# A change to a kernel

A Trainium2 kernel in Tile. Each change is traced through the code before it is run; then its result is given, and at the end why.

## The inputs

From the reference program:

~~~python
D_MODEL = 1024
BATCH = 1
SEQ = 512
DEPTH = 2
GRID_W = 64
CTX_LEN = 256
HEAD_DIM = 64
CONV_W = 512
CONV_K = 31
NA_HEADS = 8
NA_W = NA_HEADS * HEAD_DIM
NA_KH_MAX = 8
NA_KW = 16
NA_QCW = 16
NA_KCW = 32
NA_NCB = GRID_W // NA_QCW
GQA_Q_HEADS = 8
GQA_KV_HEADS = 2
GQA_Q_W = GQA_Q_HEADS * HEAD_DIM
GQA_KV_W = GQA_KV_HEADS * HEAD_DIM
Q_BLOCK = 128
N_BRANCH = 3
FFN_HIDDEN = ((8 * D_MODEL + 767) // 768) * 256
ROPE_THETA = 10000.0
EPS = 1e-6
NEG = -1e30
IN_SPLITS = (2 * CONV_W, NA_W, NA_W, NA_W, GQA_Q_W, GQA_KV_W, GQA_KV_W, N_BRANCH * D_MODEL)
IN_WIDTH = sum(IN_SPLITS)
kernel_name = "hybrid_conv_natten_gqa_diffusion_trunk"
_drawn_inputs = setup_inputs
def setup_inputs(seed: int = 0) -> dict:
    key = jax.random.key(seed)
    ks = jax.random.split(key, 23)
    L, D = DEPTH, D_MODEL
    def nrm(k, shape, s):
        return jax.random.normal(k, shape, jnp.float32) * s
    return {
        "x": nrm(ks[0], (BATCH, SEQ, D), 1.0),
        "c": nrm(ks[1], (BATCH, D), 1.0),
        "ctx": nrm(ks[2], (BATCH, CTX_LEN, D), 1.0),
        "c_ctx": nrm(ks[3], (D,), 1.0),
        "w_mod": nrm(ks[4], (L, D, 6 * D), 0.5 * D ** -0.5),
        "b_mod": nrm(ks[5], (L, 6 * D), 0.01),
        "norm1_g": 1.0 + nrm(ks[6], (L, D), 0.05),
        "norm2_g": 1.0 + nrm(ks[7], (L, D), 0.05),
        "w_in": nrm(ks[8], (L, D, IN_WIDTH), D ** -0.5),
        "conv_w": nrm(ks[9], (L, CONV_K, CONV_W), CONV_K ** -0.5),
        "conv_b": nrm(ks[10], (L, CONV_W), 0.01),
        "conv_ln_g": 1.0 + nrm(ks[11], (L, CONV_W), 0.05),
        "conv_ln_b": nrm(ks[12], (L, CONV_W), 0.01),
        "w_conv_out": nrm(ks[13], (L, CONV_W, D), CONV_W ** -0.5),
        "na_rpb": nrm(ks[14], (L, NA_HEADS, 2 * NA_KH_MAX - 1, 2 * NA_KW - 1), 0.1),
        "w_na_out": nrm(ks[15], (L, NA_W, D), NA_W ** -0.5),
        "q_norm_g": 1.0 + nrm(ks[16], (L, HEAD_DIM), 0.05),
        "k_norm_g": 1.0 + nrm(ks[17], (L, HEAD_DIM), 0.05),
        "w_gqa_out": nrm(ks[18], (L, GQA_Q_W, D), GQA_Q_W ** -0.5),
        "w_out": nrm(ks[19], (L, D, D), D ** -0.5),
        "w_ffn_in": nrm(ks[20], (L, D, 2 * FFN_HIDDEN), D ** -0.5),
        "w_ffn_out": nrm(ks[21], (L, FFN_HIDDEN, D), FFN_HIDDEN ** -0.5),
        "final_g": 1.0 + nrm(ks[22], (D,), 0.05),
    }
def setup_inputs(seed=0):
    import zlib
    import numpy as np
    out = dict(_drawn_inputs(seed))
    spreads = {}
    factors = {'b_mod': 4.298,
     'norm1_g': 6.256,
     'conv_b': 8.0,
     'conv_ln_g': 6.424,
     'conv_ln_b': 8.0,
     'na_rpb': 8.0,
     'q_norm_g': 8.0,
     'k_norm_g': 8.0}
    for name, (base, spread) in spreads.items():
        noise = np.random.default_rng([zlib.crc32(name.encode()), seed]).standard_normal(out[name].shape)
        drawn = base * np.exp(spread * noise) if base else spread * noise
        out[name] = __import__('jax').numpy.asarray(drawn.astype(out[name].dtype))
    for name, factor in factors.items():
        out[name] = (out[name] * factor).astype(out[name].dtype)
    return out
~~~

## The kernel

This version passes the check below. Parts that the changes do not touch are left out, as marked.

~~~python
from contextlib import ExitStack
import concourse.bass as bass
import concourse.tile as tile
from concourse import mybir
from concourse._compat import with_exitstack
from concourse.masks import make_identity
F32 = mybir.dt.float32
F32R = mybir.dt.float32r
AF = mybir.ActivationFunctionType
ALU = mybir.AluOpType
AX = mybir.AxisListType
PSUM = bass.MemoryType.PSUM
DRAM = bass.MemoryType.DRAM
PE = mybir.EngineType.PE
SP = mybir.EngineType.SP
P = 128
DEPTH = 2
D = 1024
KT = D // P
SEQ = 512
CTX = 256
TOK = SEQ + CTX
EPS = 1e-6
NEG = -1e30
NPRE = 3
SKEW = 3
NHID = 22
# ... lines 28 to 34 stand in the diff
NVEC = V_FINAL + 8
def f32(ap):
    return ap.bitcast(F32)
@with_exitstack
def trunk(es: ExitStack, tc: tile.TileContext, xin, cvec, vecs, gq, rope, wmod_s, wmod_r, w_in, w_gqa,
          rpb, w_br, w_out, w_fi, w_fo, out):
    nc = tc.nc
    act, dve, pool, pe, dma = nc.scalar, nc.vector, nc.gpsimd, nc.tensor, nc.sync
    cp = es.enter_context(tc.tile_pool(name="const", bufs=1))
    mp = es.enter_context(tc.tile_pool(name="main", bufs=1))
    dp = es.enter_context(tc.tile_pool(name="spill", bufs=1, space=DRAM))
    pp = es.enter_context(tc.tile_pool(name="psum", bufs=1, space=PSUM))
    NU = TUNE["nu"]
    def unit(name, dt=F32):
        return mp.tile([P, TOK], dt, tag="u", bufs=NU, name=name)
    def wide(name, dt=F32):
        return mp.tile([P, 816], dt, tag="U", bufs=6, name=name)
    def small(name, n):
        return mp.tile([P, n], F32, tag="sm%d" % n, bufs=8, name=name)
    PS_BUFS = dict(zip(("mm", "s", "t", "o"), TUNE["ps"]))
    def psum(tag, name):
        return pp.tile([P, 512], F32, tag=tag, bufs=PS_BUFS[tag], name=name)
    turn = [0]
    def psum_any(name):
        turn[0] += 1
        return psum(("mm", "s", "mm", "s", "s")[turn[0] % 5], name)
# ... lines 61 to 66 left out
    cT = cp.tile([P, KT, 2], F32, name="cT")
    dma.dma_start(cT, cvec)
    vec = cp.tile([P, NVEC], F32, name="vec")
    dma.dma_start(vec, vecs)
    cs = cp.tile([P, KT, 2], F32, name="cs")
    cth = cp.tile([P, KT, 2], F32, name="cth")
    act.activation(cth, cT, AF.Tanh, scale=0.5)
    dve.tensor_scalar(cth, cth, 0.5, 0.5, ALU.mult, ALU.add)
    dve.tensor_mul(cs, cth, cT)
    cs4 = cp.tile([P, KT, 4], F32R, name="cs4")
    dve.tensor_copy(cs4[:, :, 0:2], cs)
    dve.tensor_sub(cs4[:, :, 2:4], cs, f32(cs4[:, :, 0:2]))
    cs0 = cp.tile([P, KT, 4], F32, name="cs0")
# ... lines 80 to 83 left out
    mods = [cp.tile([P, 48, 2], F32, name="mods%d" % l) for l in range(DEPTH)]
    scl1 = [cp.tile([P, KT, 2], F32, name="scl1_%d" % l) for l in range(DEPTH)]
    scl2 = [cp.tile([P, KT, 2], F32, name="scl2_%d" % l) for l in range(DEPTH)]
# ... lines 87 to 90 left out
    xd = dp.tile([KT, P, TOK], F32, name="xd")
# ... lines 92 to 97 left out
    def load_w(src, n):
        raw = mp.tile([P, 1024], F32, tag="wraw", bufs=TUNE["rb"], name="wraw")
        dma.dma_start(raw[:, :n], src)
        hi = mp.tile([P, 1024], F32R, tag="whi", bufs=TUNE["wb"], name="whi")
        lo = mp.tile([P, 1024], F32R, tag="wlo", bufs=TUNE["wb"], name="wlo")
        act.copy(hi[:, :n], raw[:, :n])
        last_lo[0] = dve.tensor_sub(lo[:, :n], raw[:, :n], f32(hi[:, :n])).ins
        return hi, lo
    def load_wk(src, k):
        hi, lo = load_w(src, k * P)
        return (hi[:, :k * P].rearrange("p (k f) -> p k f", k=k),
                lo[:, :k * P].rearrange("p (k f) -> p k f", k=k))
    def group_steps(ps, wk, ah, al, c0, c1):
        n = len(ah)
        i = 0
        for k in range(n):
            for w, a in ((wk[0], ah), (wk[0], al), (wk[1], ah)):
                pe.matmul(ps[:, :c1 - c0], w[:, k, :], a[k][:, c0:c1], start=i == 0, stop=i == 3 * n - 1)
                i += 1
            yield 3 * (c1 - c0)
    def drain(steps):
        for _ in steps:
            pass
    def group(*args):
        drain(group_steps(*args))
    def mods_start(sp, blk):
        st = {}
        def load(kk):
            raw = sp.tile([P, 1024], F32, tag="sraw", bufs=6, name="sraw")
            dma.dma_start(raw, wmod_s[blk, kk])
            st[kk] = [(cs0, raw)]
            if kk % 2 == 1:
                hi = sp.tile([P, 1024], F32R, tag="shi", bufs=3, name="shi")
                lo = sp.tile([P, 1024], F32R, tag="slo", bufs=3, name="slo")
                act.copy(hi, raw)
                dve.tensor_sub(lo, raw, f32(hi))
                st[kk] = [(cs4, hi), (cs4, lo)]
        def mul(kk):
            if kk == 0:
                st["ps"] = psum("mm", "mps")
            for i in range(2):
                k = kk * 2 + i
                for j, (c, w) in enumerate(st[kk]):
                    pe.matmul(st["ps"][0:4, :], c[:, k, :], w[:, i * 512:i * 512 + 512],
                              start=k + j == 0, stop=k == KT - 1 and j == 1)
        def fin():
            row = sp.tile([4, 512], F32, tag="srow", bufs=2, name="srow")
            act.copy(row, st["ps"][0:4, :])
            po = psum("t", "mpo")
# ... lines 147 to 157 left out
    def mods_rest(rp, l, blk, nv=2, on_pool=False):
        st = {}
        def piece(k):
            raw = rp.tile([P, 512], F32, tag="mraw", bufs=2, name="mraw")
            dma.dma_start(raw, wmod_r[l, blk, k])
            if k == 0:
                st["a"] = mp.tile([P, 2, 512], F32, tag="macc", bufs=1, name="macc")
            a = st["a"]
            for v in range(nv):
                c = cs[:, k, v:v + 1]
                if on_pool:
                    if k == 0:
                        pool.tensor_scalar(a[:, v, :], raw, c, 1.0, ALU.mult, ALU.mult)
                    else:
                        t = rp.tile([P, 512], F32, tag="mtmp", bufs=1, name="mtmp")
                        pool.tensor_scalar(t, raw, c, 1.0, ALU.mult, ALU.mult)
                        pool.tensor_add(a[:, v, :], a[:, v, :], t)
                elif k == 0:
                    dve.tensor_scalar(a[:, v, :], raw, c, None, ALU.mult)
                else:
                    dve.scalar_tensor_tensor(a[:, v, :], raw, c, a[:, v, :], ALU.mult, ALU.add)
        def fin():
            ps = psum("t", "mps")
            a = st["a"]
# ... lines 182 to 186 left out
            dve.tensor_tensor(mods[l][:, f0:f0 + 4, 0:nv],
                              ps[:, 0:8].rearrange("p (i v) -> p i v", v=2)[:, :, 0:nv],
                              lv(l, V_BM + f0, 4).unsqueeze(2).broadcast_to([P, 4, nv]), ALU.add)
        return [lambda k=k: piece(k) for k in range(KT)] + [None, None, fin]
    def make_scale(dst, l, goff, m0, nv=2):
        for v in range(nv):
            dve.scalar_tensor_tensor(dst[:, :, v], mods[l][:, m0:m0 + 8, v], 1.0, lv(l, goff, 8),
                                     ALU.add, ALU.mult)
    def col_power(acc, offs, scale, name):
        n = len(offs)
        ps = psum("t", "ss")
        for j, o in enumerate(offs):
            pe.matmul(ps[:, j:j + 1], acc[:, o:o + P], ones[:, 0:1], start=True, stop=True)
        return power(ps, n, scale, name)
    def power(ps, n, scale, name):
        v = small(name + "v", 24)
        dve.tensor_scalar(v[:, :n], ps[:, :n], scale, EPS, ALU.mult, ALU.add)
# ... lines 204 to 206 left out
    def bcast_diag(r, n):
        dg = unit("dg")
        dve.tensor_tensor(dg[:, :n * P].rearrange("p (n t) -> p n t", t=P),
                          ident.unsqueeze(1).broadcast_to([P, n, P]),
                          r[:, :n].unsqueeze(2).broadcast_to([P, n, P]), ALU.mult)
        return dg
    def bcast_mm(dg, n, tag, name):
        res = []
        for c0 in range(0, n * P, 512):
            c1 = min(c0 + 512, n * P)
            ps = psum(tag, name)
            pe.matmul(ps[:, :c1 - c0], ones, dg[:, c0:c1], start=True, stop=True)
            res.append((ps, c0, c1))
        return res
    def bcast_cols(r, n, tag, name):
        return bcast_mm(bcast_diag(r, n), n, tag, name)
    def square_acc(xt, acc, f, c0, c1):
        if f == 0:
            act.activation(acc[:, c0:c1], xt[:, c0:c1], AF.Square)
        else:
# ... lines 227 to 261 stand in the diff
          tc.manual_schedule(engines={PE, SP, mybir.EngineType.DVE, mybir.EngineType.Activation,
                                      mybir.EngineType.Pool})):
        acc = unit("acc")
        xts = []
        blks = [mods_start(sp, blk) for blk in (0, 2, 1, 3)]
        def load_x(f):
            xt = unit("x0")
            dma.dma_start(xt, xin[f])
            square_acc(xt, acc, f, 0, TOK)
            xts.append(xt)
        rb = unit("rb")
        st = {}
        def r_part(i):
            if i == 0:
                st["r"] = col_power(acc, [j * P for j in range(TOK // P)], 1.0 / D, "n")
            elif i == 1:
                st["dg"] = bcast_diag(st["r"], TOK // P)
            else:
                for ps, c0, c1 in bcast_mm(st["dg"], TOK // P, "s", "nbc"):
                    act.copy(rb[:, c0:c1], ps[:, :c1 - c0])
        xr = {}
        H = [], []
        def xr_part(k, eng):
            xr[k] = unit("xr")
            eng.tensor_mul(xr[k], xts[k], rb)
        def norm_part(k):
            h, lo = unit("hh", F32R), unit("hl", F32R)
            t = xr[k]
            for c0, c1, v in BOTH:
                sc, sh = scl1[0][:, k, v:v + 1], mods[0][:, k, v:v + 1]
                if v == 0:
                    dve.tensor_scalar(t[:, c0:c1], t[:, c0:c1], sc, sh, ALU.mult, ALU.add)
                else:
                    act.activation(t[:, c0:c1], t[:, c0:c1], AF.Identity, bias=sh, scale=sc)
            act.copy(h, t)
            dve.tensor_sub(lo, t, f32(h))
            H[0].append(h)
            H[1].append(lo)
        kv0 = [psum(q, "gq") for q in ("mm", "s", "s", "mm", "mm", "o")]
        def kv_part(k0):
            for k in range(k0, k0 + 4):
                wh, wl = w2_first[k // 4]
                o = (k % 4) * 256
                for t, ps in enumerate(kv0):
                    for i, (a, w) in enumerate(((H[0][k], wh), (H[0][k], wl), (H[1][k], wh))):
                        pe.matmul(ps[:, :256], a[:, t * P:(t + 1) * P], w[:, o:o + 256],
                                  start=k + i == 0, stop=k == KT - 1 and i == 2)
        order = ("x0 x1 x2 x3 x4 x5 x6 x7 s0 s1 s2 s3 t0 t1 r0 t2 t3 s4 s5 t4 f0 r1 t5 r2 p0 p2 p4 p6 d1 s6 s7 w0 t6 t7 d3 "
                 "s8 s9 t8 f1 d5 s10 s11 t9 t10 t11 s12 s13 n0 d7 s14 s15 t12 f2 n1 t13 t14 t15 n2 f3 n3 g0 n4 n5 n6 n7 g4")
        for q in order.split():
            kind, i = q[0], int(q[1:])
            if kind == "w":
                w2_first = [load_w(w_gqa[0, 2, i], 1024) for i in range(2)]
            elif kind == "x":
                load_x(i)
            elif kind == "r":
                r_part(i)
            elif kind == "n":
                norm_part(i)
            elif kind in "dp":
                xr_part(i, dve if kind == "d" else pool)
            elif kind == "f":
                blks[i][2]()
            elif kind == "g":
                kv_part(i)
            else:
                blks[i // 4]["st".index(kind)](i % 4)
    for l in range(DEPTH):
# ... lines 330 to 336 stand in the diff
                while n > 0 and bg:
                    b = bg.pop(0)
                    if b is None:
                        return
                    b()
                    n -= 1
        def bg_all():
            while bg:
                bg_step(len(bg))
        hh, hl = H
        mrg = {}
        def load_branch(sl):
            yield 0
            h, lo, o = unit("aoh", F32R), unit("aol", F32R), unit("aor")
            dma.dma_start(o[:, :TQ], od[l][sl - 4, :, :TQ])
            act.copy(h[:, :TQ], o[:, :TQ])
            dve.tensor_sub(lo[:, :TQ], o[:, :TQ], f32(h[:, :TQ]))
            mrg["o", sl] = (h, lo)
        def branch(f, b):
            fp, fi = f // 2, f % 2
            if fi == 0 or ("w", fp, b) not in mrg:
                mrg["w", fp, b] = load_wk(w_br[l, b, fp], 8)
            w = mrg["w", fp, b]
            if b == 0:
                mrg["y", f] = unit("ys")
            y = mrg["y", f]
            tg = unit("tg")
            dma.dma_start(tg[:, :TQ], gd[l][b * 8 + f, :, :TQ])
            wk = (w[0][:, fi * 4:fi * 4 + 4, :], w[1][:, fi * 4:fi * 4 + 4, :])
            src = [mrg["o", b * 4 + k] for k in range(4)]
            for c0, c1 in ranges(TQ):
                ps = psum_any("br")
                yield from group_steps(ps, wk, [q[0] for q in src], [q[1] for q in src], c0, c1)
                if b == 0:
                    dve.scalar_tensor_tensor(y[:, c0:c1], tg[:, c0:c1], 1.0, ps[:, :c1 - c0], ALU.add, ALU.mult)
                else:
                    dve.scalar_tensor_tensor(tg[:, c0:c1], tg[:, c0:c1], 1.0, ps[:, :c1 - c0], ALU.add, ALU.mult)
                    pool.tensor_add(y[:, c0:c1], y[:, c0:c1], tg[:, c0:c1])
        with tc.tile_pool(name="att%d" % l, bufs=1) as ap:
            gt = ap.tile([P, 4, 64], F32, tag="gt", bufs=1, name="gt")
            dma.dma_start(gt, gq[l])
            rraw = unit("rraw")
            dma.dma_start(rraw, rope)
            rr = rraw.rearrange("p (t z d) -> p t z d", t=6, z=2)
            tabs = []
            for i, sc in ((0, 0.125), (2, 1.0)):
                tb = unit("rtab")
                tv = tb.rearrange("p (t z d) -> p t z d", t=6, z=2)
                for z in range(2):
                    g = gt[:, i + z, :].unsqueeze(1).broadcast_to([P, 6, 64])
                    dve.scalar_tensor_tensor(tv[:, :, z, :], rr[:, :, z, :], sc, g, ALU.mult, ALU.mult)
                tabs.append(tv)
            def rope_norm(raw, tok0, ntok, nh, tab):
                n = ntok * nh
                sq = unit("rsq")
                act.activation(sq[:, :n * 64], raw[:, :n * 64], AF.Square)
                ss = small("rss", 24)
                dve.tensor_reduce(ss[:, :n], sq[:, :n * 64].rearrange("p (n d) -> p n d", d=64), AX.X, ALU.add)
                dve.tensor_scalar(ss[:, :n], ss[:, :n], 1.0 / 64, EPS, ALU.mult, ALU.add)
# ... lines 396 to 398 left out
                dve.tensor_tensor(rv, rv, r[:, :n].unsqueeze(2).broadcast_to([P, n, 64]), ALU.mult)
                r4 = raw.rearrange("p (t h d) -> p t h d", t=ntok, h=nh)
                tb = unit("rtb")
                t4 = tb[:, :n * 64].rearrange("p (t h d) -> p t h d", t=ntok, h=nh)
                nlat = 0
                for t in range(ntok):
                    if tok0 + t >= 4:
                        continue
                    nlat += 1
                    x5 = r4[:, t].rearrange("p h (z s d) -> p h z s d", z=2, s=2)
                    y5 = t4[:, t].rearrange("p h (z s d) -> p h z s d", z=2, s=2)
                    s5 = tab[:, tok0 + t, 1, :].rearrange("p (z s d) -> p z s d", z=2, s=2)
                    for s in range(2):
                        dve.tensor_tensor(
                            y5[:, :, :, s, :], x5[:, :, :, 1 - s, :],
                            s5[:, :, s, :].unsqueeze(1).broadcast_to([P, nh, 2, 16]), ALU.mult)
                for t in range(ntok):
                    cc = tab[:, tok0 + t, 0, :].unsqueeze(1).broadcast_to([P, nh, 64])
                    dve.tensor_tensor(r4[:, t], r4[:, t], cc, ALU.mult)
                if nlat:
                    w = nlat * nh * 64
                    dve.tensor_add(raw[:, :w], raw[:, :w], tb[:, :w])
            FIRST = ("mm", "s", "s", "mm", "s")
            def load_gqa(ch):
                return [load_w(w_gqa[l, ch, i], 1024) for i in range(2)]
            def gqa_steps(ps, w2, t):
                i = 0
                for k in range(KT):
                    wh, wl = w2[k // 4]
                    o = (k % 4) * 256
                    for a, w in ((hh, wh), (hh, wl), (hl, wh)):
                        pe.matmul(ps[:, :256], a[k][:, t * P:(t + 1) * P], w[:, o:o + 256],
                                  start=i == 0, stop=i == 3 * KT - 1)
                        i += 1
                    yield 3 * 256
            def split2(ps, hi, lo, c0, c1, scale=None):
                n = c1 - c0
                if scale is None:
                    act.copy(hi[:, c0:c1], ps[:, :n])
                    dve.tensor_sub(lo[:, c0:c1], ps[:, :n], f32(hi[:, c0:c1]))
                else:
                    act.activation(hi[:, c0:c1], ps[:, :n], AF.Copy, scale=scale)
                    dve.scalar_tensor_tensor(lo[:, c0:c1], ps[:, :n], scale, f32(hi[:, c0:c1]),
                                             ALU.mult, ALU.subtract)
            def stack_q(hi, lo, T):
                res = []
                for h in range(2):
                    q = unit("qs", F32R)
                    dma.dma_start(f32(q)[0:64, :T], f32(hi)[h * 64:h * 64 + 64, :T])
                    dma.dma_start(f32(q)[64:128, :T], f32(lo)[h * 64:h * 64 + 64, :T])
                    res.append(q)
                return res
            def stack_k(hi, lo):
                res = []
                for h in range(2):
                    pr = []
                    for src in (hi, lo):
                        k = unit("ks", F32R)
                        dma.dma_start(f32(k)[0:64], f32(src)[h * 64:h * 64 + 64])
                        dma.dma_start(f32(k)[64:128], f32(src)[h * 64:h * 64 + 64])
                        pr.append(k)
                    res.append(pr)
                return res
            def transpose_pair(src, T, tag):
                hi = unit("th", F32R)
                lo = unit("tl", F32R)
                for c0, c1 in ranges(T):
                    ps = psum(tag, "tp")
                    for t in range(c0 // P, c1 // P):
                        pe.transpose(ps[:, t * P - c0:t * P - c0 + P], src(t), ident)
                    split2(ps, hi, lo, c0, c1)
                return hi, lo
# ... lines 471 to 482 stand in the diff
                dve.tensor_tensor(gv[t // 3][:, t % 3, :, 1, :], vps, f32(gv[t // 3][:, t % 3, :, 0, :]),
                                  ALU.subtract)
            rope_norm(kraw, 0, 6, 2, tabs[1])
            gk = []
            def turn_k():
                gk.extend(stack_k(*transpose_pair(lambda t: kraw[:, t * P:(t + 1) * P], TOK, "s")))
            gq_st = {}
            plan = []
            def next_w():
                while len(plan) > 0 and len(ready) < 2:
                    ready.append(plan.pop(0)())
                return ready.pop(0)
            ready = []
            def gqa_q_chunk(ch):
                steps = []
                def tok(t):
                    if t == 0:
                        gq_st["w"] = load_gqa(ch) if ch == 0 else next_w()
                        gq_st["raw"] = [unit("qraw") for _ in range(2)]
                    ps = psum(FIRST[t % 5] if ch == 0 else "mm", "gq")
                    yield from gqa_steps(ps, gq_st["w"], t)
                    act.copy(gq_st["raw"][t // 3][:, (t % 3) * 256:(t % 3) * 256 + 256], ps[:, :256])
# ... lines 505 to 512 left out
                def turn_pair(pr):
                    yield 0
                    raw = gq_st["raw"]
                    hi, lo = transpose_pair(
                        lambda t: raw[t // 3][:, (t % 3) * 256 + pr * P:(t % 3) * 256 + pr * P + P], TQ,
                        "s" if ch == 0 else "mm")
                    gq_st[ch * 2 + pr] = stack_q(hi, lo, TQ)
                def rope_norm_q1(raw1):
                    rope_norm(raw1[:, 0:256], 3, 1, 4, tabs[0])
                def tok_fin(t):
                    yield from tok(t)
# ... lines 524 to 527 left out
            q0 = gqa_q_chunk(0)
            for step in q0[0]:
                drain(step())
            UW = TQ + 2 * PAD + (0 if last else PAD)
            YW = UW - 2 * PAD
            utiles, ytiles = [], []
            def utile(name):
                return wide(name)[:, :UW]
# ... lines 536 to 545 left out
            def glu_gate(j):
                sg = sgs[j] = unit("sg")
                wk = load_wk(w_in[l, 4 + j], KT)
# ... lines 549 to 553 left out
            def glu_value(j):
                sg = sgs[j]
# ... lines 556 to 560 left out
                wk = load_wk(w_in[l, j], KT)
# ... lines 562 to 574 left out
            def ln_bcast(dg, name):
                bc = bcast_mm(dg, len(offs), "mm", "lbc")
# ... lines 577 to 619 left out
                dve.scalar_tensor_tensor(y[:, :YW], y[:, :YW], lv(l, V_LG + j), ln["rb"][:, :YW],
                                         ALU.mult, ALU.mult)
# ... lines 622 to 650 left out
            def na_pair(p):
                st = {}
# ... lines 653 to 694 left out
            def gate(g):
                st = {}
# ... lines 697 to 708 left out
            def unit_s(u, qi):
                K = u["k"]
                for qt in (u["qt"][qi],):
# ... lines 712 to 719 left out
                    if u["kind"] == "na":
                        k0 = 64 * (0, 1, 3, 4)[qt]
# ... lines 722 to 733 left out
                    elif u["kind"] == "gqa":
                        s1 = psum("s", "s")
                        score(s1, 0, SEQ)
                        s2 = psum("s", "s")
# ... lines 738 to 755 left out
            def unit_t(u, qi):
                nk = u["w"] // P
# ... lines 758 to 771 left out
            def unit_v(u):
# ... lines 773 to 778 left out
                if u["kind"] == "na":
                    seq = [(u["v"][SEQ + (k - 2) * P][:, h], m[:, :, k, :], c, 256) for k in (2, 3) for m in (hv, lw)]
                    for qi, qt in enumerate(u["qt"]):
                        k0 = 64 * (0, 1, 3, 4)[qt]
                        seq += [(u["v"][k0 + k * P][:, h], m[:, qi, k, :], c + qi * P, P)
                                for k in (0, 1) for m in (hv, lw)]
                else:
                    nk = u["w"] // P
                    vs = u["v"]
                    seq = [(vs(k), m[:, :, k, :], c, 256) for k in range(nk) for m in (hv, lw)]
# ... lines 789 to 809 left out
            def head_units(kind, p, sub, get):
                res = []
# ... lines 812 to 819 left out
            def gqa_get(p, sub):
                def get(u):
# ... lines 822 to 824 left out
                    k0 = 4 if u["kind"] == "ctx" else 0
# ... lines 826 to 848 left out
            def add(steps, label=None):
# ... lines 850 to 871 left out
            q1 = gqa_q_chunk(1)
# ... lines 873 to 898 left out
            done, cur, spent, bg0 = [0], [None], [0], [0]
            cols = 3 * KT * (24 * TQ + NTQ * 256 + 4 * (TQ + 2 * TOK)) + 4 * 9 * P
            nu = len(units)
# ... lines 902 to 922 left out
            def start(i, qi):
                if i >= nu:
                    return
                u = units[i]
                if qi == 0:
                    fill_to(need[units[min(i + AHEAD, nu - 1)]["need"]])
                    u["get"](u)
                unit_s(u, qi)
            with tc.manual_schedule(engines={PE}):
                for q in TUNE["seq"].split():
# ... lines 933 to 935 left out
                    elif kind == "v":
                        glu_value(i)
                    elif kind == "k":
                        turn_k()
                    elif kind == "q":
                        drain(q0[1][i]())
                    elif kind == "s":
                        start(i // 2, i % 2)
                    else:
                        bg_step(i)
                bg0[0] = len(bg)
                for i, u in enumerate(units):
                    a = cols * i // (nu - 3)
                    b = cols // (nu - 3)
# ... lines 950 to 960 left out
                    if i == nu - 4:
                        fill_to(att_fills)
                        bg_all()
                fill_to(len(fills))
        with tc.tile_pool(name="mrg%d" % l, bufs=1) as gp:
            for sl in (4, 5, 6):
                drain(load_branch(sl))
            yh, yl = [], []
            for f in range(KT):
                for b in ((1,) if f < NPRE else (0, 2, 1)):
                    drain(branch(f, b))
                y = mrg["y", f]
                h = gp.tile([P, TOK], F32R, tag="yhl", bufs=16, name="yh")
                lo = gp.tile([P, TOK], F32R, tag="yhl", bufs=16, name="yl")
                act.activation(h[:, :TQ], y[:, :TQ], AF.Copy, scale=0.5)
                dve.scalar_tensor_tensor(lo[:, :TQ], y[:, :TQ], 0.5, f32(h[:, :TQ]), ALU.mult, ALU.subtract)
                yh.append(h)
# ... lines 978 to 997 stand in the diff
                for blk in (10, 11):
                    bg += mods_rest(fp_, 0, blk)
                for blk in range(10):
                    bg += mods_rest(fp_, 1, blk, 2 if blk < 4 else 1)
                    if blk == 3:
                        bg.append(lambda: make_scale(scl1[1], 1, V_N1, 8))
                    if blk == 9:
                        bg.append(lambda: make_scale(scl2[1], 1, V_N2, 32, 1))
            else:
# ... lines 1007 to 1072 stand in the diff
    a = {k: np.asarray(v) for k, v in i.items()}
    perm = np.arange(SEQ).reshape(8, 8, 8).transpose(1, 0, 2).reshape(-1)
    def c(t):
        return np.ascontiguousarray(t)
    def fm(t):
        return t.T.reshape(KT, P, -1)
    d = {}
    d["xin"] = c(np.concatenate([fm(a["x"][0][perm]), fm(a["ctx"][0])], axis=2))
    d["cvec"] = c(np.stack([a["c"][0], a["c_ctx"]], -1).reshape(KT, P, 2).transpose(1, 0, 2))
    def cols(t, n):
        return t.reshape(n, P).T
    vs = []
    for l in range(L):
        vs += [cols(a["norm1_g"][l], 8), cols(a["norm2_g"][l], 8), cols(a["conv_b"][l], 4),
               cols(a["conv_ln_g"][l], 4), cols(a["conv_ln_b"][l], 4),
               a["conv_w"][l].reshape(TAPS, 4, P).transpose(2, 1, 0).reshape(P, 4 * TAPS),
               cols(a["b_mod"][l], 48)]
    vs.append(cols(a["final_g"], 8))
# ... lines 1091 to 1093 left out
    d["gq"] = c(np.broadcast_to(g4[:, None], (L, P, 4, 64)))
    freqs = np.power(np.float32(10000.0), -np.arange(0, 32, 2, dtype=np.float32) / np.float32(32))
    tabs = np.zeros((TOK, 2, 64), np.float32)
    tabs[:, 0] = 1.0
    for half, pos in ((0, perm // 64), (1, perm % 64)):
# ... lines 1099 to 1101 left out
        tabs[:SEQ, 0, b:b + 16] = co
        tabs[:SEQ, 0, b + 16:b + 32] = co
        tabs[:SEQ, 1, b:b + 16] = -si
        tabs[:SEQ, 1, b + 16:b + 32] = si
    d["rope"] = c(tabs.reshape(6, P, 2, 64).transpose(1, 0, 2, 3).reshape(P, TOK))
    wm = a["w_mod"]
    d["wmod_s"] = c(wm[0, :, :2048].reshape(4, 2, P, 4, 512).transpose(3, 0, 2, 1, 4).reshape(4, 4, P, 1024))
    d["wmod_r"] = c(wm.reshape(L, KT, P, 12, 512).transpose(0, 3, 1, 2, 4))
    def ftiles(w):
        n = w.shape[2] // P
        return w.reshape(L, KT, P, n, P).transpose(0, 3, 2, 1, 4).reshape(L, n, P, KT * P)
# ... lines 1113 to 1115 left out
    d["w_gqa"] = c(g.transpose(0, 4, 1, 3, 2, 5).reshape(L, 3, 2, P, 1024))
# ... lines 1117 to 1133 left out
    d["w_out"] = c(ftiles(a["w_out"]))
    d["w_fi"] = c(ftiles(a["w_ffn_in"]).reshape(L, 2, NHID, P, 1024).transpose(0, 2, 1, 3, 4))
    d["w_fo"] = c(a["w_ffn_out"].reshape(L, NHID, P, KT, P).transpose(0, 3, 2, 1, 4))
    return d, perm
def kernel(**inputs):
# ... lines 1139 to 1143 left out
    args = {k: nc.dram_tensor(k, v.shape, mybir.dt.from_np(v.dtype), kind="ExternalInput").ap()
            for k, v in arrays.items()}
    args["out"] = nc.dram_tensor("out", (KT, P, SEQ), F32, kind="ExternalOutput").ap()
# ... lines 1147 to 1150 left out
    res = np.empty((1, SEQ, D), np.float32)
    res[0, perm] = o.T
    return res
~~~

## The check

Each version is built for the chip and then run in the instruction-level simulator with its race detector on. The run must end, and the outputs must be finite and agree with the reference within bounds. A version can fail by a data race, a semaphore race, a deadlock, NaN or inf, wrong values, a read of memory that it has not written, or a refusal by the build. The simulator fills memory that was never written with NaN and refuses most reads of bytes that still belong to an earlier tile. Tile gives a tile its slot at its first write; tiles of one tag take their slots in the order in which the code first writes them, while other ready work may be reordered; a deadlock over slots is found when the kernel is built. The race detector takes semaphore waits and drains, with what follows from them, as order. Queue order serves between TensorE's matmuls and transposes, except in the row-tile case below; on another engine it does not order a compute instruction's write after an earlier compute instruction's read, whatever the distance. It also counts as data races, when nothing orders them, two engines on one PSUM bank and 32-partition quadrant, reads included; two matmuls from different row tiles of one tiling mode into one bank and quadrant; and two Pool instructions in which different Q7 cores both read or both write the same 16 partitions, the cores being counted from each operand's start partition. A wait on an engine's compute instruction covers its earlier compute instructions. Most reads of SBUF or PSUM bytes last written under another tensor's name are refused, padding included.

## Change 1, to the kernel above

~~~diff
--- before.py
+++ after.py
@@ -28,7 +28,7 @@
 HID_CHUNKS = ((0, 8), (8, 7), (15, 7))
 TAPS = 31
 PAD = 15
-TUNE = dict(nu=31, hid=14, ahead=0, ps=(3, 2, 2, 1), rb=2, seq="g0 v0 k0 b5 g1 q0 v1 b5 g2 s0 v2 s1 b5 g3 s2 v3 q1 b15 s3", ub=6, mp=False, bgp=1.2, gp=(4, 4, 4, 4), wb=3, bgi=1)
+TUNE = dict(nu=31, hid=14, ahead=0, ps=(3, 2, 2, 1), rb=2, seq="g0 v0 k0 b5 g1 q0 v1 b5 g2 s0 v2 s1 b5 g3 s2 v3 q1 b15 s3", ub=6, mp=False, bgp=1.2, gp=(4, 4, 4, 4), wb=3, hk=(3, 0, 2, 4, 2, 5))
 V_N1, V_N2, V_CB, V_LG, V_LB, V_CW, V_BM = 0, 8, 16, 20, 24, 28, 152
 V_LAYER = 200
 V_FINAL = DEPTH * V_LAYER
@@ -227,35 +227,53 @@
             sq = unit("sq")
             act.activation(sq[:, c0:c1], xt[:, c0:c1], AF.Square)
             dve.tensor_add(acc[:, c0:c1], acc[:, c0:c1], sq[:, c0:c1])
-    def norm_mod(xts, acc, segs, l, scl, m0, H=None):
-        lo_c, hi_c = segs[0][0], segs[-1][1]
-        n = (hi_c - lo_c) // P
-        r = col_power(acc, [lo_c + j * P for j in range(n)], 1.0 / D, "n")
-        bc = bcast_cols(r, n, "s", "nbc")
-        if H is None:
-            H = [], []
+    def seg_sums(acc, c0, c1):
+        return col_power(acc, [c0 + j * P for j in range((c1 - c0) // P)], 1.0 / D, "n")
+    def norm_seg(xts, r, seg, l, scl, m0, H):
+        c0, c1, v = seg
+        ps = bcast_cols(r, (c1 - c0) // P, "s", "nbc")[0][0]
         for k in range(KT):
             t = unit("nt")
             if len(H[0]) <= k:
                 H[0].append(unit("hh", F32R))
                 H[1].append(unit("hl", F32R))
             h, lo = H[0][k], H[1][k]
-            for c0, c1, v in segs:
-                ps, b0 = [(q, lo_c + q0) for q, q0, q1 in bc if lo_c + q0 <= c0 < lo_c + q1][0]
-                dve.scalar_tensor_tensor(t[:, c0:c1], xts[k][:, c0:c1], scl[:, k, v:v + 1],
-                                         ps[:, c0 - b0:c1 - b0], ALU.mult, ALU.mult)
-                sh = mods[l][:, m0 + k, v:v + 1]
-                act.activation(h[:, c0:c1], t[:, c0:c1], AF.Identity, bias=sh)
-                dve.scalar_tensor_tensor(lo[:, c0:c1], t[:, c0:c1], sh, f32(h[:, c0:c1]), ALU.add, ALU.subtract)
-        return H
+            dve.scalar_tensor_tensor(t[:, c0:c1], xts[k][:, c0:c1], scl[:, k, v:v + 1], ps[:, :c1 - c0],
+                                     ALU.mult, ALU.mult)
+            sh = mods[l][:, m0 + k, v:v + 1]
+            act.activation(h[:, c0:c1], t[:, c0:c1], AF.Identity, bias=sh)
+            dve.scalar_tensor_tensor(lo[:, c0:c1], t[:, c0:c1], sh, f32(h[:, c0:c1]), ALU.add, ALU.subtract)
+    def weave(gens, hooks):
+        live, n = list(gens), 0
+        while live:
+            live = [g for g in live if next(g, None) is not None]
+            if n in hooks:
+                hooks[n]()
+            n += 1
+    def skewed_out(segs, T, load, mul, done, norms):
+        s0, s1 = segs
+        whole = [s1, s0] if s0[2] != s1[2] else [(0, T, 0)]
+        n0 = KT - SKEW
+        wks = {}
+        for f in range(n0):
+            wk = load(f)
+            for q in whole:
+                drain(mul(f, wk, q))
+                done(f, q)
+        for f in range(n0, KT):
+            wks[f] = load(f)
+            drain(mul(f, wks[f], s0))
+            done(f, s0)
+        for f in range(n0, KT):
+            hooks = {}
+            if f == n0:
+                hooks = {TUNE["hk"][0]: norms[0][0]}
+            elif f == n0 + 1:
+                hooks = {TUNE["hk"][1]: norms[0][1]}
+            weave([mul(f, wks[f], s1)], hooks)
+            done(f, s1)
     def ranges(T):
         return [(c0, min(c0 + 512, T)) for c0 in range(0, T, 512)]
-    def skewed(segs, T, skew=True):
-        if not skew:
-            return [(f, q, None) for f in range(KT) for q in segs]
-        whole = segs if segs[0][2] != segs[1][2] else [(0, T, 0)]
-        res = [(f, q, None) for f in range(KT - SKEW) for q in whole]
-        return res + [(f, q, q if f == KT - 1 else None) for q in segs for f in range(KT - SKEW, KT)]
     BOTH = [(0, SEQ, 0), (SEQ, TOK, 1)]
     w2_first = []
     with (tc.tile_pool(name="start", bufs=1) as sp,
@@ -330,7 +348,7 @@
         last = l == DEPTH - 1
         TQ = SEQ if last else TOK
         NTQ = TQ // P
-        segs = [(0, 256, 0), (256, SEQ, 0)] if last else BOTH
+        segs = [(0, 256, 0), (256, SEQ, 0)] if last else [(SEQ, TOK, 1), (0, SEQ, 0)]
         bg = []
         def bg_step(n, after=None):
             with tc.issue_after(after or last_lo[0]):
@@ -471,12 +489,13 @@
             w2 = load_gqa(2) if l else w2_first
             kraw = unit("kraw")
             gv = [unit("gv", F32R).rearrange("p (t h z d) -> p t h z d", t=3, h=2, z=2) for _ in range(2)]
+            if l:
+                kv0 = [psum(q, "gq") for q in ("mm", "mm", "mm", "s", "o", "t")]
+                weave([gqa_steps(kv0[t], w2, t) for t in (4, 5)], {TUNE["hk"][4]: norms[1][0], TUNE["hk"][5]: norms[1][1]})
+                weave([gqa_steps(kv0[t], w2, t) for t in range(4)], {})
+                manual.__exit__(None, None, None)
             for t in range(6):
-                if l == 0:
-                    ps = kv0[t]
-                else:
-                    ps = psum(FIRST[t % 5], "gq")
-                    drain(gqa_steps(ps, w2, t))
+                ps = kv0[t]
                 act.copy(kraw[:, t * P:(t + 1) * P], ps[:, 0:P])
                 vps = ps[:, P:2 * P].rearrange("p (h d) -> p h d", h=2)
                 act.copy(gv[t // 3][:, t % 3, :, 0, :], vps)
@@ -978,20 +997,32 @@
                 yl.append(lo)
             xts = [unit("xn") for _ in range(KT)]
             acc = unit("acc")
-            H = None
-            wks = {}
-            for f, (c0, c1, v), end in skewed(segs, TQ):
-                if f not in wks:
-                    wks[f] = load_wk(w_out[l, f], KT)
-                xo = gp.tile([P, SEQ], F32, tag="xo", bufs=2, name="xo")
+            H = [], []
+            NL, XT, AC = l, xts, acc
+            def load_o(f):
+                return load_wk(w_out[l, f], KT)
+            def mul_o(f, wk, seg):
+                c0, c1, _ = seg
+                xo = mrg["xo", f, c0] = gp.tile([P, SEQ], F32, tag="xo", bufs=2, name="xo")
                 dma.dma_start(xo[:, :c1 - c0], xin[f, :, c0:c1] if l == 0 else xd[f, :, c0:c1])
-                ps = psum_any("wo")
-                group(ps, wks[f], yh, yl, c0, c1)
-                dve.scalar_tensor_tensor(xts[f][:, c0:c1], ps[:, :c1 - c0], mods[l][:, 16 + f, v:v + 1],
-                                         xo[:, :c1 - c0], ALU.mult, ALU.add)
-                square_acc(xts[f], acc, f, c0, c1)
-                if end:
-                    H = norm_mod(xts, acc, [end], l, scl2[l], 24, H)
+                ps = mrg["po", f, c0] = psum_any("wo")
+                yield from group_steps(ps, wk, yh, yl, c0, c1)
+            def done_o(f, seg):
+                c0, c1, v = seg
+                dve.scalar_tensor_tensor(XT[f][:, c0:c1], mrg["po", f, c0][:, :c1 - c0], mods[l][:, 16 + f, v:v + 1],
+                                         mrg["xo", f, c0][:, :c1 - c0], ALU.mult, ALU.add)
+                square_acc(XT[f], AC, f, c0, c1)
+            def norms_of(segs, scl, m0, nl):
+                res = []
+                for q in segs:
+                    st = {}
+                    res.append((lambda q=q, st=st: st.update(r=seg_sums(AC, q[0], q[1])),
+                                lambda q=q, st=st: norm_seg(XT, st["r"], q, nl, scl, m0, H)))
+                return res
+            manual = tc.manual_schedule(engines={PE})
+            manual.__enter__()
+            norms = norms_of(segs, scl2[l], 24, l)
+            skewed_out(segs, TQ, load_o, mul_o, done_o, norms)
         hh, hl = H
         with tc.tile_pool(name="ffn%d" % l, bufs=1) as fp_:
             if not last:
@@ -1007,66 +1038,103 @@
                 for blk in (10, 11):
                     bg += mods_rest(fp_, 1, blk, 1)
             slots = [6 if last else 3 * (NHID - 7) + 8 * 2]
+            hid = {}
+            def hidden(i):
+                if i not in hid:
+                    hid[i] = dict(sg=fp_.tile([P, TOK], F32, tag="sg", bufs=2, name="sg"),
+                                  h=fp_.tile([P, TOK], F32R, tag="hid", bufs=TUNE["hid"], name="hidh"),
+                                  lo=wide("hidl", F32R) if i % 2 else
+                                  fp_.tile([P, TOK], F32R, tag="hid", bufs=TUNE["hid"], name="hidl"))
+                return hid[i]
+            def gate_f(i, c0, c1, tag=None):
+                d = hidden(i)
+                if "wg" not in d:
+                    d["wg"] = load_wk(w_fi[l, i, 0], KT)
+                ps = psum(tag, "fg") if tag else psum_any("fg")
+                yield from group_steps(ps, d["wg"], hh, hl, c0, c1)
+                act.activation(d["sg"][:, c0:c1], ps[:, :c1 - c0], AF.Silu)
+            def up_f(i, c0, c1, tag=None):
+                d = hidden(i)
+                if "wu" not in d:
+                    d["wu"] = load_wk(w_fi[l, i, 1], KT)
+                ps = psum(tag, "fu") if tag else psum_any("fu")
+                yield from group_steps(ps, d["wu"], hh, hl, c0, c1)
+                sg, h, lo = d["sg"], d["h"], d["lo"]
+                dve.tensor_mul(sg[:, c0:c1], ps[:, :c1 - c0], sg[:, c0:c1])
+                act.copy(h[:, c0:c1], sg[:, c0:c1])
+                d["done"] = dve.tensor_sub(lo[:, c0:c1], sg[:, c0:c1], f32(h[:, c0:c1])).ins
+            def load_f(f):
+                wk = load_wk(w_fo[l, f, :, k0:k0 + nk, :], nk)
+                bg_step(-(-len(bg) // max(1, slots[0])))
+                slots[0] -= 1
+                return wk
+            def mul_f(f, wk, seg):
+                c0, c1, _ = seg
+                ps = mrg["pf", f, c0] = psum_any("fo")
+                yield from group_steps(ps, wk, gh, gl, c0, c1)
+            def done_f(f, seg):
+                c0, c1, v = seg
+                dve.scalar_tensor_tensor(XT[f][:, c0:c1], mrg["pf", f, c0][:, :c1 - c0], mods[l][:, 40 + f, v:v + 1],
+                                         XT[f][:, c0:c1], ALU.mult, ALU.add)
+                if lastc:
+                    square_acc(XT[f], AC, f, c0, c1)
+                    if not last and v == 0:
+                        dma.dma_start(xd[f, :, c0:c1], XT[f][:, c0:c1])
             for ci, (k0, nk) in enumerate(HID_CHUNKS):
                 lastc = ci == len(HID_CHUNKS) - 1
-                gh, gl = [], []
+                if ci == 0:
+                    for (c0, c1, _), tags, hooks in ((segs[0], "ott", {TUNE["hk"][2]: norms[1][0],
+                                                                      TUNE["hk"][3]: norms[1][1]}),
+                                                     (segs[1], ("mm",) * 3, {})):
+                        weave([gate_f(0, c0, c1, tags[0]), up_f(0, c0, c1, tags[1]), gate_f(1, c0, c1, tags[2])], hooks)
+                    manual.__exit__(None, None, None)
+                    for c0, c1 in ranges(TQ):
+                        drain(up_f(1, c0, c1))
                 for i in range(k0, k0 + nk):
-                    rs = [(c0, c1) for c0, c1, v in segs] if i < 3 else ranges(TQ)
-                    sg = fp_.tile([P, TOK], F32, tag="sg", bufs=2, name="sg")
-                    wk = load_wk(w_fi[l, i, 0], KT)
-                    for c0, c1 in rs:
-                        ps = psum_any("fg")
-                        group(ps, wk, hh, hl, c0, c1)
-                        act.activation(sg[:, c0:c1], ps[:, :c1 - c0], AF.Silu)
-                    wk = load_wk(w_fi[l, i, 1], KT)
-                    h = fp_.tile([P, TOK], F32R, tag="hid", bufs=TUNE["hid"], name="hidh")
-                    lo = (wide("hidl", F32R) if i % 2 else
-                          fp_.tile([P, TOK], F32R, tag="hid", bufs=TUNE["hid"], name="hidl"))
-                    for c0, c1 in rs:
-                        ps = psum_any("fu")
-                        group(ps, wk, hh, hl, c0, c1)
-                        dve.tensor_mul(sg[:, c0:c1], ps[:, :c1 - c0], sg[:, c0:c1])
-                        act.copy(h[:, c0:c1], sg[:, c0:c1])
-                        done = dve.tensor_sub(lo[:, c0:c1], sg[:, c0:c1], f32(h[:, c0:c1])).ins
-                    gh.append(h)
-                    gl.append(lo)
-                    if i >= TUNE["bgi"]:
-                        bg_step(-(-3 * len(bg) // max(1, slots[0])), done)
+                    if i >= 2:
+                        for c0, c1 in ranges(TQ):
+                            drain(gate_f(i, c0, c1))
+                        for c0, c1 in ranges(TQ):
+                            drain(up_f(i, c0, c1))
+                    if i >= 1:
+                        bg_step(-(-3 * len(bg) // max(1, slots[0])), hid[i]["done"])
                     slots[0] -= 3
-                if lastc:
-                    acc = unit("acc")
-                    bg_all()
-                    H = None
-                wks = {}
-                for f, (c0, c1, v), end in skewed(segs if lastc else [(c0, c1, v) for v, (c0, c1) in
-                                                                      enumerate(ranges(TQ))], TQ, lastc):
-                    if f not in wks:
-                        wks[f] = load_wk(w_fo[l, f, :, k0:k0 + nk, :], nk)
-                        bg_step(-(-len(bg) // max(1, slots[0])))
-                        slots[0] -= 1
-                    ps = psum_any("fo")
-                    group(ps, wks[f], gh, gl, c0, c1)
-                    dve.scalar_tensor_tensor(xts[f][:, c0:c1], ps[:, :c1 - c0], mods[l][:, 40 + f, v:v + 1],
-                                             xts[f][:, c0:c1], ALU.mult, ALU.add)
-                    if not lastc:
-                        continue
-                    square_acc(xts[f], acc, f, c0, c1)
-                    if not last:
-                        if v == 0:
-                            dma.dma_start(xd[f, :, c0:c1], xts[f][:, c0:c1])
-                        if end:
-                            H = norm_mod(xts, acc, [end], 1, scl1[1], 0, H)
-                    elif end:
-                        c0, c1, _ = end
-                        n = (c1 - c0) // P
-                        r = col_power(acc, [c0 + j * P for j in range(n)], 1.0 / D, "fn")
-                        ps = bcast_cols(r, n, "s", "fbc")[0][0]
-                        for q in range(KT):
+                gh = [hid[i]["h"] for i in range(k0, k0 + nk)]
+                gl = [hid[i]["lo"] for i in range(k0, k0 + nk)]
+                if not lastc:
+                    for f in range(KT):
+                        wk = load_f(f)
+                        for v, (c0, c1) in enumerate(ranges(TQ)):
+                            drain(mul_f(f, wk, (c0, c1, v)))
+                            done_f(f, (c0, c1, v))
+                    continue
+                AC = unit("acc")
+                bg_all()
+                H = [], []
+                manual = tc.manual_schedule(engines={PE})
+                manual.__enter__()
+                if not last:
+                    norms = norms_of(segs, scl1[1], 0, 1)
+                else:
+                    def final(q, st):
+                        c0, c1, _ = q
+                        ps = bcast_cols(st["r"], (c1 - c0) // P, "s", "fbc")[0][0]
+                        for k in range(KT):
                             o = unit("of")
-                            dve.scalar_tensor_tensor(o[:, :c1 - c0], xts[q][:, c0:c1],
-                                                     vec[:, V_FINAL + q:V_FINAL + q + 1], ps[:, :c1 - c0],
+                            dve.scalar_tensor_tensor(o[:, :c1 - c0], XT[k][:, c0:c1],
+                                                     vec[:, V_FINAL + k:V_FINAL + k + 1], ps[:, :c1 - c0],
                                                      ALU.mult, ALU.mult)
-                            dma.dma_start(out[q, :, c0:c1], o[:, :c1 - c0])
+                            dma.dma_start(out[k, :, c0:c1], o[:, :c1 - c0])
+                    norms = []
+                    for q in segs:
+                        st = {}
+                        norms.append((lambda q=q, st=st: st.update(r=seg_sums(AC, q[0], q[1])),
+                                      lambda q=q, st=st: final(q, st)))
+                skewed_out(segs, TQ, load_f, mul_f, done_f, norms)
+                if last:
+                    norms[1][0]()
+                    norms[1][1]()
+                    manual.__exit__(None, None, None)
 def layout(i):
     import numpy as np
     L = DEPTH
~~~

### Trace

**Step 1. Hunks, in order.**
- `TUNE`: `bgi` goes, `hk=(3, 0, 2, 4, 2, 5)` arrives; `ps=(3, 2, 2, 1)` is kept.
- `norm_mod` and `skewed` become `seg_sums`, `norm_seg`, `weave`, `skewed_out`. PSUM tags "t" and "s", unit tiles `nt`, `hh`, `hl`, `dg`.
- `segs` for layer 0 is now `[(512,768,1),(0,512,0)]`.
- Layer 1 k/v: six PSUM tiles `("mm","mm","mm","s","o","t")`, two weaves, then `manual.__exit__`.
- Merge output: generator `mul_o` and plain function `done_o`, closures `XT`, `AC`, `H`; `manual_schedule(engines={PE})` is entered and left open.
- FFN: `hid` dictionary, `gate_f`/`up_f`, a weave of three groups with hooks at chunk 0, then exit of the manual schedule; the last chunk enters it again.

**Step 2. Closures.** Could `norms[1]` of the merge see rebound names? The lambdas read `AC`, `XT` and `H` when called. `AC = unit("acc")` and `H = [], []` are rebound only in the last chunk, after chunk 0 has called `norms[1]`. The layer 0 to layer 1 pair is called in the gqa weave, before `XT` is set again in the layer 1 merge. `hh, hl = H` takes the list objects, and `norms[0][1]` has filled them by then. `q` and `st` are bound as defaults. Names are sound.

**Step 3. Merge output, layer 0.** `n0 = 5`, `whole = [s1, s0]` since v differs.
- f=0: both segments, `square_acc` with f==0 writing `acc` first in each.
- f=5,6,7 on (512,768).
- Then f=5 on (0,512): `group_steps` has 8 yields, and the hook at n=3 runs `seg_sums`, two matmuls into a "t" tile. No other "t" tile is open here, so a slot exists.
- f=6: the hook at n=0 runs `norm_seg`, one "s" tile. `psum_any` may hold one "s" tile for f=6 itself; the older ones are read by `done_o` calls already written. Two slots serve.
- f=7 runs without a hook.

All columns 512..768 of `XT` and `acc` are complete before `norms[0][0]`. The `xo` tag has 2 buffers and only one group is open at a time. Nothing stops here.

**Step 4. Unit slots.** The peak is XT 8, acc 1, H 16, making 25, plus `sq`, `dg` and one or two `nt`, against 31. At layer 1 start `rraw` and two `rtab` are added: 28 plus `dg` plus `nt`, 30 while `rraw` lives. `rraw` is freed by the table instructions, which depend on nothing in the weave. `kraw` and `gv` are first written after the weave. This fits on the printed lines.

**Step 5. FFN chunk 0, first weave, layer 0.** The lines are
`for (c0, c1, _), tags, hooks in ((segs[0], "ott", {TUNE["hk"][2]: norms[1][0], TUNE["hk"][3]: norms[1][1]}), ...`
and `weave([gate_f(0, c0, c1, tags[0]), up_f(0, c0, c1, tags[1]), gate_f(1, c0, c1, tags[2])], hooks)`.
Iterating "ott" gives tags "o", "t", "t". `PS_BUFS` is mm 3, s 2, t 2, o 1.

Round n=0: `gate_f(0)` takes the "o" tile and runs three matmuls for k=0. `up_f(0)` takes "t" slot 0 and `gate_f(1)` takes "t" slot 1. All three have been first-written.
Round n=1: k=1 of all three.
Round n=2: k=2 of all three, then `hooks[2]`, which is `norms[1][0]`.

That calls `seg_sums(AC, 0, 512)`, then `col_power`, whose line is `ps = psum("t", "ss")`, followed by four matmuls `pe.matmul(ps[:, j:j + 1], ...)`. This is a third "t" tile.

**Step 6. Can a "t" slot come free in time?** The `up_f(0)` tile has accessors beyond round 2: matmuls for k=3..7 (rounds 3..7), then `dve.tensor_mul(sg[:, c0:c1], ps[:, :c1 - c0], ...)` after the generator's last step, at round 8. The `gate_f(1)` tile likewise has k=3..7 and then its `Silu` activation at round 8. A slot is released only after every accessor of its tile, so neither is released before the k=7 matmuls have run.

Could the scheduler place those k=3..7 matmuls ahead of the `ss` matmul? `manual = tc.manual_schedule(engines={PE})` was entered in the merge phase, and the first `manual.__exit__(None, None, None)` reached stands after both weaves of chunk 0. TensorE is therefore under the manual schedule, and its instructions keep the written order. The `ss` matmul precedes k=3 of all three groups on the queue.

The cycle: the `ss` matmul needs a "t" slot; a "t" slot needs k=7 of `up_f(0)` or of `gate_f(1)` and then its reader; k=3 stands behind the `ss` matmul on TensorE. No other engine can break it. Might an earlier "t" tile be what occupies a slot instead, with one more to spare? No: the count of two is fixed, and both are held by the open groups.

**Step 7. Do the hooks really fire while the groups are open?** `weave` tests `if n in hooks` after each round, starting from n=0. With `len(ah)` equal to 8 the groups need rounds 0..7 for their matmuls. `hk[2]` is 2 and `hk[3]` is 4, both inside. `ps[:, :c1-c0]` is 256 columns in a separate tile per bank, and `psum()` always allocates a full 512-column tile, so tiles of one tag do not share a bank.

**Step 8. Contrast with the layer 1 weave.** There `gqa_steps` for t=4,5 hold "o" and "t", so the hook at n=2 finds the second "t" slot, and the hook at n=5 takes an "s" slot with `kv0[3]` needing the other. Those counts close. The FFN weave has one "t" tile more than that.

**Step 9. Remaining places.** Background pacing: the steps start at i=1, with `slots` at 58 and `-3*len(bg)`, the same numbers as the removed `bgi=1` form. Both fins of blocks 10 and 11 are written by i=7, before `done_f` reads `mods[0][:, 40 + f]`. `hid[1]["done"]` is set by the separate `up_f(1)` drain. The `hid` tag needs 12 tiles in chunk 0 against 14. In the last chunk `load_f` calls `bg_step(0)`, since `bg_all()` emptied the list. The pool "mrg" closes while the manual schedule is open; the printed lines do not show whether the builder minds.

The bank rules of the Trainium skill's PSUM page, one matmul output within one 2 KiB bank and 8 banks in all, agree with 3+2+2+1. All eight banks are spoken for by the tags, so no spare bank exists.

**Step 10. Weighing.** No race, shape or operand fault appears in the traced lines. The finding of steps 5 and 6 does not depend on timing: it is a wait cycle over "t" slots in layer 0, which slot allocation meets when the kernel is built. The forecast is a deadlock reported by the build at the `ss` tile in the first FFN weave.

Verdict before the run: it deadlocks (chance of passing: 5 in 100).

### Result

The version deadlocked.

~~~text
DeadlockException: Deadlock detected!
Tile whi_9057 (needed by I-9059, InstTensorCopy from kernel.py::103) is waiting for a slot of tag 'whi' (without tag= or offset=, a tile's tag is its name) of pool 'main' (bufs=3); all of that tag's slots are held by whi_8830, whi_8840, whi_8853.
Tile mraw_9126 (needed by I-9127, InstDMACopy from kernel.py::162) is waiting for a slot of tag 'mraw' (without tag= or offset=, a tile's tag is its name) of pool 'ffn0' (bufs=2); all of that tag's slots are held by mraw_9117, mraw_9122.
Tile wraw_9207 (needed by I-9208, InstDMACopy from kernel.py::100) is waiting for a slot of tag 'wraw' (without tag= or offset=, a tile's tag is its name) of pool 'main' (bufs=2); all of that tag's slots are held by wraw_9055, wraw_9149.
Tile ss_8879 (needed by I-8880, InstMatmult from kernel.py::199) is waiting for a slot of tag 't' of pool 'psum' (bufs=2); all of that tag's slots are held by fg_8857, fu_8844.
If the tiles on a line above must be live at the same time, raise bufs= for their tag or give some of them another tag.
  line 1215, in kernel: with tile.TileContext(nc) as tc:
~~~

## Trying a fix

Steps 5 and 6 found this fault: ss_8879 waits for tag 't' (bufs=2), held by fg_8857 of gate_f(1) and fu_8844 of up_f(0). The tags "ott" set it off. One of those groups can use another tag; "s" has a slot to spare beside nbc.

~~~diff
--- before.py
+++ after.py
@@ -1084,5 +1084,5 @@
                 lastc = ci == len(HID_CHUNKS) - 1
                 if ci == 0:
-                    for (c0, c1, _), tags, hooks in ((segs[0], "ott", {TUNE["hk"][2]: norms[1][0],
+                    for (c0, c1, _), tags, hooks in ((segs[0], "ots", {TUNE["hk"][2]: norms[1][0],
                                                                       TUNE["hk"][3]: norms[1][1]}),
                                                      (segs[1], ("mm",) * 3, {})):
~~~

The open groups hold one "o", one "t" and one "s" tile. The hook at 2 takes the second "t" slot, the hook at 4 the second "s" slot, and earlier tiles there end in readers that wait on no later matmul. The three weights held match wb=3, and the second weave uses "mm" alone. The layer 1 weave closes by the same count. What remains is the manual schedule kept open across pool exits, and lines left out, a moderate risk. Chance of passing: 82 in 100.

The patched version passed the check.

The run confirms that with one of the three groups on "s" the build finds no wait cycle and the check passes, manual schedule across pool exits included; the patched version was not run on a chip. The patch cures the fault for the check and adds no wait beyond slot reuse. It keeps all three interleaved groups and both hooks, and gives up the spare "s" slot in that weave.

## Why change 1 failed

The deciding rule is slot count plus written order: under `tc.manual_schedule(engines={PE})` a hook's tile that TensorE writes first needs a slot that is free already, or that comes free without any TensorE instruction written after the tile's first write. It comes from the code and the message; no skill page is needed. Before the change, `group` ran each accumulation to its end before `norm_mod` asked for a tile, so no half-written group held a "t" slot there.

On a chip. The build stops while the instructions are being ordered, so no program exists and nothing reaches a chip.

The trace in hindsight. The forecast was right, and steps 5 and 6 decided it.

Recounted, these numbers of step 9 hold: 61 slots less 3 gives 58; the fins fall at i=4 and i=7; chunk 0 takes 8 + 4 = 12 `hid` tiles.

Step 9 left open whether "mrg" may close under an open manual schedule. The patched version keeps that structure and passed, so the builder accepts it. The run also bears out that the unit slots of step 4 and the layer 1 weave of step 8 cause no deadlock, though it does not confirm each count. The first fault hid no second one that the check finds.

To carry over. When a change interleaves accumulation groups on a TensorE kept in written order and calls hooks between their steps, count per PSUM tag the tiles still open at each hook plus the tile the hook takes, against that tag's bufs.
